# Interleaving the first gate and up units of the last feed-forward block over the contraction tiles, with both weight splits done before the pooled additions

A Trainium2 kernel in raw Bass, reviewed for correctness before it was run.

## The reference

~~~python
import numpy as np
import jax
import jax.numpy as jnp
from jax import lax
D_MODEL = 1024
BATCH = 1
SEQ = 512
DEPTH = 2
HEAD_DIM = 64
N_HEADS_A = D_MODEL // (2 * HEAD_DIM)
N_KV_GROUPS = 2
HEADS_PER_GROUP = N_HEADS_A // N_KV_GROUPS
A_WIDTH = N_HEADS_A * HEAD_DIM
KV_WIDTH = N_KV_GROUPS * HEAD_DIM
ROPE_DIM = HEAD_DIM // 4
ROPE_THETA = 500000.0
CMP_BLOCK = 32
CMP_STRIDE = 16
CMP_HIDDEN = 2 * HEAD_DIM
SEL_BLOCK = 64
SEL_TOPK = 16
WINDOW = 512
Q_CHUNK = 128
N_BRANCH = 3
CONV_WIDTH = 3
B_WIDTH = D_MODEL - A_WIDTH
P_IN = A_WIDTH + 6 * KV_WIDTH + N_BRANCH * N_HEADS_A + 3 * B_WIDTH
POOL_WINDOWS = (2, 4, 8, 16)
POOL_GROUP = D_MODEL // len(POOL_WINDOWS)
D_FF = 2816
N_EVEN = (DEPTH + 1) // 2
N_ODD = DEPTH // 2
EPS = 1e-6
NEG = -1e30
kernel_name = 'hybrid_nsa_shortconv_pool_macaron'
def rms_norm(x, g):
    xf = x.astype(jnp.float32)
    y = xf * lax.rsqrt(jnp.mean(xf * xf, axis=-1, keepdims=True) + EPS)
    return (y * g.astype(jnp.float32)).astype(x.dtype)
def swiglu(h, wg, wu, wd):
    return (jax.nn.silu(h @ wg) * (h @ wu)) @ wd
def rope_tables(pos):
    freqs = ROPE_THETA ** (-jnp.arange(0, ROPE_DIM, 2, dtype=jnp.float32) / ROPE_DIM)
    ang = pos.astype(jnp.float32)[..., None] * freqs
    return jnp.cos(ang), jnp.sin(ang)
def apply_partial_rope(x, cos, sin):
    half = ROPE_DIM // 2
    shp = cos.shape[:2] + (1,) * (x.ndim - 3) + (half,)
    c = cos.reshape(shp)
    s = sin.reshape(shp)
    xf = x.astype(jnp.float32)
    x1, x2, rest = xf[..., :half], xf[..., half:ROPE_DIM], xf[..., ROPE_DIM:]
    out = jnp.concatenate([x1 * c - x2 * s, x2 * c + x1 * s, rest], axis=-1)
    return out.astype(x.dtype)
def cmp_block_index(seq):
    n_cmp = (seq - CMP_BLOCK) // CMP_STRIDE + 1
    return np.arange(n_cmp)[:, None] * CMP_STRIDE + np.arange(CMP_BLOCK)[None, :]
def compress(kv, pos_emb, w1, w2, idx):
    bsz = kv.shape[0]
    blocks = kv[:, idx] + pos_emb[None, None, :, None, :]
    blocks = blocks.transpose(0, 1, 3, 2, 4).reshape(bsz, idx.shape[0], N_KV_GROUPS, CMP_BLOCK * HEAD_DIM)
    return jax.nn.gelu(blocks @ w1) @ w2
def masked_softmax(s, mask):
    return jax.nn.softmax(jnp.where(mask, s.astype(jnp.float32), NEG), axis=-1)
def nsa_core(q, kc, vc, ks, vs, kw, vw, gates, blk_end):
    bsz, seq = q.shape[0], q.shape[1]
    n_chunks = seq // Q_CHUNK
    n_sel = seq // SEL_BLOCK
    k_eff = min(SEL_TOPK, n_sel)
    scale = HEAD_DIM ** -0.5
    G, Hg, d = N_KV_GROUPS, HEADS_PER_GROUP, HEAD_DIM
    cmp_start = np.arange(blk_end.shape[0]) * CMP_STRIDE
    sel_start_np = np.arange(n_sel) * SEL_BLOCK
    overlap = jnp.asarray(((cmp_start[:, None] < sel_start_np[None, :] + SEL_BLOCK)
                           & (cmp_start[:, None] + CMP_BLOCK > sel_start_np[None, :])).astype(np.float32))
    sel_start = jnp.asarray(sel_start_np)
    blk_end_j = jnp.asarray(blk_end)
    ks_blocks = ks.reshape(bsz, n_sel, SEL_BLOCK, G, d).transpose(0, 3, 1, 2, 4)
    vs_blocks = vs.reshape(bsz, n_sel, SEL_BLOCK, G, d).transpose(0, 3, 1, 2, 4)
    kw_pad = jnp.pad(kw, ((0, 0), (WINDOW, 0), (0, 0), (0, 0)))
    vw_pad = jnp.pad(vw, ((0, 0), (WINDOW, 0), (0, 0), (0, 0)))
    gather_blocks = jax.vmap(jax.vmap(lambda blocks, ix: blocks[ix]))
    def chunk(args):
        c, q_c, g_c = args
        t = c * Q_CHUNK + jnp.arange(Q_CHUNK)
        s = jnp.einsum('bqghd,bngd->bghqn', q_c, kc) * scale
        valid = blk_end_j[None, :] <= t[:, None]
        p_cmp = masked_softmax(s, valid) * jnp.any(valid, axis=-1)[:, None].astype(jnp.float32)
        o_cmp = jnp.einsum('bghqn,bngd->bqghd', p_cmp.astype(vc.dtype), vc)
        imp = jnp.einsum('bghqn,nm->bgqm', p_cmp, overlap)
        cur = (t // SEL_BLOCK) * SEL_BLOCK
        forced = (sel_start[None, :] == cur[:, None]) | (sel_start[None, :] == 0)
        imp = jnp.where(sel_start[None, :] <= t[:, None], imp, -1.0)
        imp = jnp.where(forced, 1e4, imp)
        _, sel = lax.top_k(imp, k_eff)
        kg = gather_blocks(ks_blocks, sel)
        vg = gather_blocks(vs_blocks, sel).reshape(bsz, G, Q_CHUNK, k_eff * SEL_BLOCK, d)
        kpos = sel[..., None] * SEL_BLOCK + jnp.arange(SEL_BLOCK)
        mask_s = (kpos <= t[:, None, None]).reshape(bsz, G, 1, Q_CHUNK, k_eff * SEL_BLOCK)
        s = jnp.einsum('bqghd,bgqksd->bghqks', q_c, kg) * scale
        s = s.reshape(bsz, G, Hg, Q_CHUNK, k_eff * SEL_BLOCK)
        p = masked_softmax(s, mask_s)
        o_slc = jnp.einsum('bghqj,bgqjd->bqghd', p.astype(vg.dtype), vg)
        kwc = lax.dynamic_slice_in_dim(kw_pad, c * Q_CHUNK, WINDOW + Q_CHUNK, axis=1)
        vwc = lax.dynamic_slice_in_dim(vw_pad, c * Q_CHUNK, WINDOW + Q_CHUNK, axis=1)
        kpos_w = c * Q_CHUNK - WINDOW + jnp.arange(WINDOW + Q_CHUNK)
        diff = t[:, None] - kpos_w[None, :]
        mask_w = (diff >= 0) & (diff < WINDOW) & (kpos_w[None, :] >= 0)
        s = jnp.einsum('bqghd,bkgd->bghqk', q_c, kwc) * scale
        p = masked_softmax(s, mask_w)
        o_win = jnp.einsum('bghqk,bkgd->bqghd', p.astype(vwc.dtype), vwc)
        return g_c[..., 0:1] * o_cmp + g_c[..., 1:2] * o_slc + g_c[..., 2:3] * o_win
    q_chunks = q.reshape(bsz, n_chunks, Q_CHUNK, G, Hg, d).swapaxes(0, 1)
    g_chunks = gates.reshape(bsz, n_chunks, Q_CHUNK, G, Hg, N_BRANCH).swapaxes(0, 1)
    out = lax.map(chunk, (jnp.arange(n_chunks), q_chunks, g_chunks))
    return out.swapaxes(0, 1).reshape(bsz, seq, A_WIDTH)
def causal_shift(v, n):
    return jnp.pad(v, ((0, 0), (n, 0), (0, 0)))[:, :v.shape[1]]
def hybrid_mixer(h, positions, w_in, q_norm, k_norm, cmp_pos, cmp_w1, cmp_w2, conv_w, w_out):
    bsz, seq, _ = h.shape
    G, Hg, d = N_KV_GROUPS, HEADS_PER_GROUP, HEAD_DIM
    proj = h @ w_in
    sizes = [A_WIDTH] + [KV_WIDTH] * 6 + [N_BRANCH * N_HEADS_A] + [B_WIDTH] * 3
    q, kc, vc, ks, vs, kw, vw, gates, u, gate_b, gate_c = jnp.split(
        proj, np.cumsum(sizes)[:-1].tolist(), axis=-1)
    cos, sin = rope_tables(positions)
    q = apply_partial_rope(rms_norm(q.reshape(bsz, seq, G, Hg, d), q_norm), cos, sin)
    ks = apply_partial_rope(rms_norm(ks.reshape(bsz, seq, G, d), k_norm[1]), cos, sin)
    kw = apply_partial_rope(rms_norm(kw.reshape(bsz, seq, G, d), k_norm[2]), cos, sin)
    vs = vs.reshape(bsz, seq, G, d)
    vw = vw.reshape(bsz, seq, G, d)
    idx = cmp_block_index(seq)
    blk_end = idx[:, -1]
    kc = compress(kc.reshape(bsz, seq, G, d), cmp_pos[0], cmp_w1[0], cmp_w2[0], idx)
    vc = compress(vc.reshape(bsz, seq, G, d), cmp_pos[1], cmp_w1[1], cmp_w2[1], idx)
    cos_c, sin_c = rope_tables(positions[:, blk_end])
    kc = apply_partial_rope(rms_norm(kc, k_norm[0]), cos_c, sin_c)
    gates = jax.nn.sigmoid(gates.astype(jnp.float32)).reshape(bsz, seq, G, Hg, N_BRANCH).astype(h.dtype)
    o_a = nsa_core(q, kc, vc, ks, vs, kw, vw, gates, blk_end)
    v = gate_c * u
    y = conv_w[2] * v + conv_w[1] * causal_shift(v, 1) + conv_w[0] * causal_shift(v, 2)
    o_b = gate_b * y
    return jnp.concatenate([o_a, o_b], axis=-1) @ w_out
def pool_mixer(h, w, scale):
    seq = h.shape[1]
    hf = h.astype(jnp.float32)
    cs = jnp.concatenate([jnp.zeros_like(hf[:, :1]), jnp.cumsum(hf, axis=1)], axis=1)
    t = np.arange(seq)
    outs = []
    for gi, win in enumerate(POOL_WINDOWS):
        sl = slice(gi * POOL_GROUP, (gi + 1) * POOL_GROUP)
        lo = np.maximum(t + 1 - win, 0)
        cnt = jnp.asarray(np.minimum(t + 1, win).astype(np.float32))
        mean = (cs[:, 1:, sl] - cs[:, lo, sl]) / cnt[None, :, None]
        outs.append((mean - hf[..., sl]).astype(h.dtype) @ w[gi])
    return jnp.concatenate(outs, axis=-1) * scale
def setup_inputs(seed: int = 0) -> dict:
    key = jax.random.key(seed)
    ks = jax.random.split(key, 20)
    f32 = jnp.float32
    def nrm(k, shape, fan_in):
        return jax.random.normal(k, shape, f32) * (fan_in ** -0.5)
    def gain(k, shape):
        return 1.0 + 0.02 * jax.random.normal(k, shape, f32)
    x = jax.random.normal(ks[0], (BATCH, SEQ, D_MODEL), f32)
    positions = jnp.broadcast_to(jnp.arange(SEQ, dtype=jnp.int32), (BATCH, SEQ))
    return {
        'x': x,
        'positions': positions,
        'ffn_norm': gain(ks[1], (DEPTH, 2, D_MODEL)),
        'ffn_w_gate': nrm(ks[2], (DEPTH, 2, D_MODEL, D_FF), D_MODEL),
        'ffn_w_up': nrm(ks[3], (DEPTH, 2, D_MODEL, D_FF), D_MODEL),
        'ffn_w_down': nrm(ks[4], (DEPTH, 2, D_FF, D_MODEL), D_FF),
        'mix_norm': gain(ks[5], (DEPTH, D_MODEL)),
        'hyb_w_in': nrm(ks[6], (N_EVEN, D_MODEL, P_IN), D_MODEL),
        'hyb_q_norm': gain(ks[7], (N_EVEN, HEAD_DIM)),
        'hyb_k_norm': gain(ks[8], (N_EVEN, N_BRANCH, HEAD_DIM)),
        'hyb_cmp_pos': 0.02 * jax.random.normal(ks[9], (N_EVEN, 2, CMP_BLOCK, HEAD_DIM), f32),
        'hyb_cmp_w1': nrm(ks[10], (N_EVEN, 2, CMP_BLOCK * HEAD_DIM, CMP_HIDDEN), CMP_BLOCK * HEAD_DIM),
        'hyb_cmp_w2': nrm(ks[11], (N_EVEN, 2, CMP_HIDDEN, HEAD_DIM), CMP_HIDDEN),
        'hyb_conv_w': nrm(ks[12], (N_EVEN, CONV_WIDTH, B_WIDTH), CONV_WIDTH),
        'hyb_w_out': nrm(ks[13], (N_EVEN, A_WIDTH + B_WIDTH, D_MODEL), A_WIDTH + B_WIDTH),
        'pool_w': nrm(ks[14], (N_ODD, len(POOL_WINDOWS), POOL_GROUP, POOL_GROUP), POOL_GROUP),
        'pool_scale': 0.5 + 0.05 * jax.random.normal(ks[15], (N_ODD, D_MODEL), f32),
    }
def reference(x, positions, ffn_norm, ffn_w_gate, ffn_w_up, ffn_w_down, mix_norm,
              hyb_w_in, hyb_q_norm, hyb_k_norm, hyb_cmp_pos, hyb_cmp_w1, hyb_cmp_w2,
              hyb_conv_w, hyb_w_out, pool_w, pool_scale):
    for layer in range(DEPTH):
        h = rms_norm(x, ffn_norm[layer, 0])
        x = x + 0.5 * swiglu(h, ffn_w_gate[layer, 0], ffn_w_up[layer, 0], ffn_w_down[layer, 0])
        h = rms_norm(x, mix_norm[layer])
        i = layer // 2
        if layer % 2 == 0:
            x = x + hybrid_mixer(h, positions, hyb_w_in[i], hyb_q_norm[i], hyb_k_norm[i],
                                 hyb_cmp_pos[i], hyb_cmp_w1[i], hyb_cmp_w2[i],
                                 hyb_conv_w[i], hyb_w_out[i])
        else:
            x = x + pool_mixer(h, pool_w[i], pool_scale[i])
        h = rms_norm(x, ffn_norm[layer, 1])
        x = x + 0.5 * swiglu(h, ffn_w_gate[layer, 1], ffn_w_up[layer, 1], ffn_w_down[layer, 1])
    return x
_drawn_inputs = setup_inputs
def setup_inputs(seed=0):
    import zlib
    import numpy as np
    out = dict(_drawn_inputs(seed))
    spreads = {}
    factors = {'ffn_norm': 3.444,
     'hyb_q_norm': 8.0,
     'hyb_k_norm': 8.0,
     'hyb_cmp_pos': 8.0,
     'pool_scale': 8.0}
    for name, (base, spread) in spreads.items():
        noise = np.random.default_rng([zlib.crc32(name.encode()), seed]).standard_normal(out[name].shape)
        drawn = base * np.exp(spread * noise) if base else spread * noise
        out[name] = jnp.asarray(drawn.astype(out[name].dtype))
    for name, factor in factors.items():
        out[name] = (out[name] * factor).astype(out[name].dtype)
    return out
~~~

## The kernel before

This version passed the check below.

Parts that the change does not touch are left out, as marked.

~~~python
from contextlib import ExitStack
import numpy as np
import concourse.bass as bass
from concourse import mybir
F32 = mybir.dt.float32
F32R = mybir.dt.float32r
BF16 = mybir.dt.bfloat16
I32 = mybir.dt.int32
ALU = mybir.AluOpType
ACT = mybir.ActivationFunctionType
AX_X = mybir.AxisListType.X
P = 128
T = 512
D = 1024
KD = D // P
F = 2816
KF = F // P
KH2 = KF // 2
DH = 64
HEADS = 8
NQ = 4
NC = 31
NCP = 32
EPS = 1e-6
NEG = -1e30
TE = T + 16
PW = 2 * TE
COL_Q, COL_KC, COL_VC, COL_KS, COL_VS, COL_KW, COL_VW, COL_G = 0, 512, 640, 768, 896, 1024, 1152, 1280
COL_U = COL_G + 24
COL_GB = COL_U + 512
COL_GC = COL_GB + 512
U_FFN = {0: 0}
U_MIX = U_FFN[0] + 2 * KF + 2 * KD
U_W1 = U_MIX + 7
U_LOOP = U_W1 + 4
U_OUT = U_LOOP + 16
U_FFN[1] = U_OUT + KD
U_FFN[2] = U_FFN[1] + 2 * KF + 2 * KD
U_TAIL = U_FFN[2] + 2 * KF + 2 * KD - 4
U_GROUP = (U_TAIL + 2, U_TAIL + 4, U_TAIL + 6, U_TAIL + 7)
U_FFN[3] = U_TAIL + 8
U_END = U_FFN[3] + 2 * KF + 2 * KD
BLOCKS = [KD] * U_END
DMAS = [1] * U_END
# ... lines 45 to 55 left out
XG_OF = {version: version for version in range(6)}
WINDOWS = (2, 4, 8, 16)
BAND_AT = (0, 129, 260, 395)
N_BAND = 538
SUMS_OF = {1: 1, 2: 2, 3: 3, 5: 4}
LATE = NQ
COPY_ORDER = (0, 1, 4, 3, 2, 5, 6, 7)
FIRST_ORDER = (1, 0, 2, 3, 4, 5, 6, 7)
def tile_order(version):
    return [*range(LATE, KD - 1), *range(LATE), KD - 1] if version == 2 else [*range(KD)]
STATS = ["x0", "x1", "ks", "kw", "q0", "q1", "q2", "kc", "q3", "x2", "x3", "x4", "x5"]
AUX = ["gains", "rows", "pos", "rot_ks", "rot_kw", "t_vs", "t_vw", "t_gates", "rot_q0", "rot_q1", "rot_q2", "w2", "rot_kc",
       "t_vc", "rot_q3"]
LAST_P = 24
OUT_AFTER = ((0, 1), (2, 3), (4, 5), (6, 7))
OUT_PARTS = ((0, 2), (2, 4), (4, 6), (6, 7), (7, 8))
R_FFN, R_MIX, R_PSC, R_CONV, R_QN, R_KN, R_POS, N_ROWS = 0, 32, 48, 56, 68, 69, 72, 104
C_ID, C_ONE, C_BLK, C_ROT, C_MASK = 0, 128, 256, 384, 512
C_CMASK = 640
C_FREQ = 768
C_VALID = 769
N_CONST = 770
C_BAND = P
# ... lines 79 to 111 left out
PI_PARTS = circle_parts()
ROUND = 1.5 * 2.0 ** 23
# ... lines 114 to 117 left out
def build(nc, A, out):
    with ExitStack() as ctx:
        def sb(name, shape, dt=F32, where=ctx):
            return where.enter_context(nc.sbuf_tensor(name, shape, dt))
        def sem(name):
            return ctx.enter_context(nc.semaphore(name))
# ... lines 124 to 191 left out
        ps_s = ctx.enter_context(nc.psum_tensor("ps_s", [P, 4, T], F32))
        ps_y = ctx.enter_context(nc.psum_tensor("ps_y", [P, 2, T], F32))
        ps_stat = ctx.enter_context(nc.psum_tensor("ps_stat", [P, T], F32))
        ps_aux = ctx.enter_context(nc.psum_tensor("ps_aux", [P, T], F32))
# ... lines 196 to 301 left out
        freq = consts[:, C_FREQ:C_FREQ + 1]
        def tile_of(tensor, d):
            return tensor[:, bass.ds(d * T, T)]
        turned_banks = [ps_y[:, 0, :], ps_y[:, 1, :], ps_stat[:, :], ps_s[:, 3, :], ps_s[:, 1, :], ps_aux[:, :],
                        ps_y[:, 0, :], ps_y[:, 1, :]]
        squared_tokens = [work[:, 0, :], work[:, 1, :], *(scratch[:, i, :] for i in range(4)), rstd[:, :], cos_t[:, 0:T]]
# ... lines 308 to 311 left out
        def turned_parts(slot_):
            if slot_:
                return pt_b[:, 0, :], pt_b[:, 1, :]
            return xg_hi[:, 4 * T:8 * T], xg_lo[:, 4 * T:8 * T]
        def prob_of(s):
            if s % 4 < 2:
# ... lines 318 to 321 left out
        late_banks = [ps_stat[:, :], ps_y[:, 0, :], ps_y[:, 1, :], ps_aux[:, :]]
        z_banks = [[ps_s[:, b, :] for b in range(NQ)], late_banks]
        band_banks = [ps_s[:, 1, :], ps_s[:, 2, :], ps_s[:, 3, :], ps_aux[:, :], ps_stat[:, :], ps_y[:, 0, :], ps_y[:, 1, :],
                      ps_s[:, 1, :]]
        def band(g, b):
            width = min(T, b * P + P - 1 + WINDOWS[g]) - b * P
# ... lines 328 to 334 left out
        def _(sp):
# ... lines 336 to 339 left out
            def load(n, i, *parts):
                at_least(sp, lo_ready, n - 3 + 4 * i)
                for dst, src in parts:
                    sp.dma_start(dst, src).then_inc(raw_landed[n % 4], 16)
# ... lines 344 to 382 left out
            def load_bands():
                sp.wait_ge(unit_done, U_OUT + KD)
                sp.wait_ge(x_ready, 3 * KD)
                early = N_CONST + N_BAND
# ... lines 387 to 390 left out
            def load_tail():
                w = A["ffn_w_down"][1, 0]
                for n in range(U_TAIL, U_FFN[3]):
                    if n in U_GROUP:
                        load(n, 0, (raw[:, n % 4, 0:4 * P].rearrange("p (k f) -> p k f", k=2),
                                    blocks_of(A["pool_w"][0, U_GROUP.index(n)])))
                    else:
                        d, h = (KD - 2, n - U_TAIL) if n < U_TAIL + 2 else (KD - 1, (n - U_TAIL - 3) // 2)
                        load(n, 0, (slot(n, KH2), blocks_of(w[h * KH2 * P:(h + 1) * KH2 * P, d * P:(d + 1) * P])))
            load_ffn(0)
# ... lines 401 to 432 left out
        def _(pe):
            mm = nc.tensor.matmul
            def three(bank, hi, lo, x_hi, x_lo, first, last, **kw):
                mm(bank, hi, x_hi, start=first, stop=False, **kw)
                mm(bank, hi, x_lo, start=False, stop=False, **kw)
# ... lines 438 to 441 left out
            def total_stat(version):
                pe.wait_ge(ss_lo_ready, SUMS_OF[version])
                at_least(pe, ms_ready, STATS.index(f"x{version}"))
                mm(ps_stat[:, :], ones_r[:, :], ss_parts[:, 0, :], start=True, stop=False)
                mm(ps_stat[:, :], ones_r[:, :], ss_parts[:, 1, :], start=False, stop=True).then_inc(stat_done, 1)
            def first_unit():
                for place, k in enumerate(FIRST_ORDER):
                    if place == 2:
                        turn_x(NQ - 1, range(4, KD - 1))
                        for q in range(NQ):
                            turn_x(q, (KD - 1,))
                    hi, lo = (w[:, 0, k * P:(k + 1) * P] for w in (w_hi, w_lo))
                    pe.wait_ge(xg_hi_ready, place + 1)
                    if place == 0:
                        pe.wait_ge(hi_ready, 1)
                    mm(ps_s[:, 0, :], hi, tile_of(xg_hi, k), start=place == 0, stop=False)
                    pe.wait_ge(xg_lo_ready, place + 1)
                    mm(ps_s[:, 0, :], hi, tile_of(xg_lo, k), start=False, stop=False)
                    if place == 0:
                        pe.wait_ge(lo_ready, 1)
                    last_mm = mm(ps_s[:, 0, :], lo, tile_of(xg_hi, k), start=False, stop=place == KD - 1)
                last_mm.then_inc(unit_done, 1)
            def unit(n, i, bank, x_hi, x_lo, k0=0, first=True, last=True, version=None, midway=None):
                pe.wait_ge(lo_ready, n + 1 + 4 * i)
                order = range(BLOCKS[n]) if version is None else tile_order(version)
                for place, k in enumerate(order):
                    if midway and place == midway[0]:
                        midway[1]()
                    if version is not None:
                        pe.wait_ge(xg_lo_ready, KD * XG_OF[version] + place + 1)
                    last_mm = three(bank, w_hi[:, n % 2, k * P:(k + 1) * P], w_lo[:, n % 2, k * P:(k + 1) * P],
                                    tile_of(x_hi, k0 + k), tile_of(x_lo, k0 + k),
                                    first and place == 0, last and place == BLOCKS[n] - 1)
                last_mm.then_inc(unit_done, 1)
            def up(ffn, version, i, peeled):
                for u in range(4):
                    n, f = U_FFN[ffn] + u, 2 * i + u // 2
                    at_least(pe, up_scaled if u % 2 else gate_scaled, KF * ffn + f - 1)
                    fresh = peeled and u == 0
                    if peeled and version == 0:
                        if u == 0:
                            first_unit()
                            continue
                        if u >= 2:
                            pe.wait_ge(x_ready, COPY_ORDER.index(4 if u == 2 else 3) + 1)
                    stat_unit, stat_place = (2, 2) if version == 5 else (1, 4)
                    unit(n, i, ps_s[:, (u % 2) * 2 + u // 2, :], xg_hi, xg_lo, version=version if fresh else None,
                         midway=(stat_place, lambda: total_stat(version)) if peeled and u == stat_unit and version else None)
                    if peeled and version == 0:
                        if u == 2:
                            spread_rstd()
                            turn_rows()
                        if u == 3:
                            pe.wait_ge(aux_free, AUX.index("pos"))
                            pe.wait_ge(pos_ready, 1)
                            mm(ps_aux[:, :], ones[0:1, :], pos_f[0:1, :], start=True, stop=True).then_inc(aux_done, 1)
            def spread_rstd():
                pe.wait_ge(const_landed, 16)
                pe.wait_ge(diag_ready, 1)
                for q in range(NQ):
                    last_mm = mm(ps_stat[:, q * P:(q + 1) * P], ones, work2[:, q * P:(q + 1) * P], start=True, stop=True)
                last_mm.then_inc(stat_done, 1)
            def turn_rows():
                pe.wait_ge(rows_landed, 16 * 8)
                pe.wait_ge(x_ready, COPY_ORDER.index(5) + 1)
                nc.tensor.transpose(ps_aux[:, 0:N_ROWS], rows[:, :], ident[0:N_ROWS, 0:N_ROWS]).then_inc(aux_done, 1)
            def down(ffn, version_out, i, leaving=False):
                for u in range(4):
                    n, d, h = U_FFN[ffn] + 2 * KF + u, 2 * i + u // 2, u % 2
                    if h == 0:
                        pe.wait_ge(x_ready, KD * version_out + d - 1)
                    pe.wait_ge(act_lo_ready, KF * ffn + (h + 1) * KH2)
                    unit(n, i, ps_y[:, u // 2, :], act_hi, act_lo, k0=h * KH2, first=(h == 0), last=(h == 1))
                    if leaving:
                        for o in OUT_AFTER[u]:
                            leave(o)
            def leave(d):
                pe.wait_ge(x_ready, KD * 6 + d + 1)
                at_least(pe, out_copied, d - 3)
                for q in range(NQ):
                    t = nc.tensor.transpose(ps_s[:, d % 4, q * P:(q + 1) * P], x_t[:, d * T + q * P:d * T + (q + 1) * P],
                                            ident)
                t.then_inc(out_turned, 1)
            def run_ffn(ffn, version, version_out):
                up(ffn, version, 0, True)
                with pe.Fori(1, KF // 2) as i:
                    up(ffn, version, i, False)
                with pe.Fori(0, KD // 2 - (ffn >= 2)) as i:
                    down(ffn, version_out, i)
                if ffn == 3:
                    down(ffn, version_out, KD // 2 - 1, leaving=True)
            pe.wait_ge(ident_landed, 16)
            pe.wait_ge(gains_landed, 16)
            nc.tensor.transpose(ps_aux[:, 0:R_MIX], rows[0:R_MIX, :], ident[0:R_MIX, 0:R_MIX]).then_inc(aux_done, 1)
            def turn_x(q, tiles):
                pe.wait_ge(x_landed[NQ * (tiles[0] // 4) + q], 16)
                for d in tiles:
                    if d == 5 and q == 0:
                        pe.wait_ge(aux_free, 1)
                    if d >= 6 and q == 0:
                        pe.wait_ge(x_ready, COPY_ORDER.index(d - 6) + 1)
                    turned = nc.tensor.transpose(turned_banks[d][:, q * P:(q + 1) * P], x_in[:, q, d * P:(d + 1) * P], ident)
# ... lines 544 to 550 left out
            def project(n, i, p, **kw):
                at_least(pe, proj_scaled, p - 3 + 4 * i)
                unit(n, i, ps_y[:, 0, :] if p == LAST_P else ps_s[:, p % 4, :], xg_hi, xg_lo, **kw)
            def aux_start(name, i=0):
                pe.wait_ge(aux_free, AUX.index(name) + i)
# ... lines 556 to 570 left out
            def compress(c):
# ... lines 572 to 574 left out
                for h in range(2):
                    n = U_W1 + 2 * c + h
                    pe.wait_ge(lo_ready, n + 1)
                    for k in range(KD):
                        at = (h * KD + k) * 2 * NCP
                        b_hi, b_lo = (pt_b[:, c, part + at:part + at + 2 * NCP].unsqueeze(1).to_broadcast([P, 4, 2 * NCP])
                                      for part in (0, 2 * T))
                        last_mm = three(ps_s[:, p % 4, 0:8 * NCP],
                                        w_hi[:, n % 2, k * P:(k + 1) * P], w_lo[:, n % 2, k * P:(k + 1) * P],
                                        b_hi, b_lo, h == 0 and k == 0, h == 1 and k == KD - 1)
                    last_mm.then_inc(unit_done, 1)
            project(U_MIX, 0, 0, version=1)
            project(U_MIX + 1, 0, 1, midway=(2, lambda: total_stat(1)))
# ... lines 588 to 618 left out
            for c in range(2):
                pe.wait_ge(hid_lo_ready, c + 1)
                last_mm = three(ps_aux[:, c * 2 * NCP:(c + 1) * 2 * NCP], w2_hi[:, c, :], w2_lo[:, c, :],
                                hid_hi[:, c, :], hid_lo[:, c, :], True, True)
            last_mm.then_inc(aux_done, 1)
            def kc_stat():
                pe.wait_ge(head_sq, head_tiles("kc"))
# ... lines 626 to 637 left out
            def scores(j, s):
# ... lines 639 to 645 left out
                for br in range(2):
                    bank = ps_s[:, 2 * (s % 2) + br, :]
                    mm(bank[:, 0:wide], query, k_hi[:, br, g, 0:wide], start=True, stop=False)
                    mm(bank[:, c * P:width], ident_b[:, :], mask_b[:, 0:P], start=False, stop=False)
                    last_mm = mm(bank[:, 0:wide], query, k_lo[:, br, g, 0:wide], start=False, stop=True)
                last_mm.then_inc(qk_done, 1)
            def scores_c(j, g):
                pe.wait_ge(qp_lo_ready, 2 * j + g + 1)
                if g or not isinstance(j, int):
                    pe.wait_ge(c_pt_lo_ready, 2 * j + g)
                for c in range(NQ):
# ... lines 657 to 659 left out
                    mm(bank, ident_b[:, :], mask_b[:, P + c * NCP:P + (c + 1) * NCP], start=False, stop=False)
                    last_mm = mm(bank, query, kc_lo[:, g, :], start=False, stop=True)
                last_mm.then_inc(c_qk_done, 1)
            def turn_c(j, g):
                pe.wait_ge(c_p_scaled, 2 * j + g + 1)
# ... lines 665 to 676 left out
            def values(j, pair):
# ... lines 678 to 683 left out
                pe.wait_ge(c_pt_lo_ready, 2 * j + pair // 2 + 1)
                three(bank, vc_hi[:, :], vc_lo[:, :], ptc[:, 0, queries], ptc[:, 1, queries], True, False)
                for br in range(2):
                    for k in range(2 * half_pair + 2):
                        at = (br * 4 + k) * 2 * P
                        last_mm = three(bank, v_hi[:, br, k * P:(k + 1) * P], v_lo[:, br, k * P:(k + 1) * P],
                                        p_hi[:, at:at + 2 * P], p_lo[:, at:at + 2 * P],
                                        False, br == 1 and k == 2 * half_pair + 1)
                last_mm.then_inc(pv_done, 1)
            def attend(j, first=False, last=False):
                for s in range(8):
# ... lines 695 to 721 left out
            def from_conv(d):
                n = U_OUT + d
                at_least(pe, x_ready, KD * 2 + d - 1 if d > 1 else 0)
                pe.wait_ge(lo_ready, n + 1)
                for k in range(4, KD):
                    three(ps_s[:, 2 + d % 2, :], w_hi[:, n % 2, k * P:(k + 1) * P], w_lo[:, n % 2, k * P:(k + 1) * P],
                          tile_of(ob_hi, k - 4), tile_of(ob_lo, k - 4), k == 4, False)
            def from_attention(d):
                n = U_OUT + d
                for k in range(4):
                    last_mm = three(ps_s[:, 2 + d % 2, :], w_hi[:, n % 2, k * P:(k + 1) * P],
                                    w_lo[:, n % 2, k * P:(k + 1) * P],
                                    tile_of(xg_hi, k), tile_of(xg_lo, k), False, k == 3)
                last_mm.then_inc(unit_done, 1)
            from_conv(0)
            values(3, 3)
# ... lines 738 to 751 left out
            def mix(g, b, k):
                n, bank = U_GROUP[g], z_banks[g // 2][b][:, g % 2 * 2 * P:(g % 2 + 1) * 2 * P]
                token_hi, token_lo = (x[:, (2 * g + k) * T + b * P:(2 * g + k) * T + (b + 1) * P] for x in (xg_hi, xg_lo))
                w_h, w_l = (w[:, n % 2, k * 2 * P:(k + 1) * 2 * P] for w in (w_hi, w_lo))
                mm(bank, token_hi, w_h, start=k == 0, stop=False)
                mm(bank, token_hi, w_l, start=False, stop=False)
                return mm(bank, token_lo, w_h, start=False, stop=k == 1)
            def mix_group(g):
                pe.wait_ge(lo_ready, U_GROUP[g] + 1)
                pe.wait_ge(xg_lo_ready, KD * XG_OF[4] + 2 * g + 2)
                for b in range(NQ):
                    for k in range(2):
                        last_mm = mix(g, b, k)
                last_mm.then_inc(unit_done, 1)
            def token_sums():
                pe.wait_ge(ss_step, KD * 5)
                pe.wait_ge(sq_ready, KD * 4)
                for b in range(NQ):
                    mm(ps_aux[:, b:b + 1], ss[:, b * P:(b + 1) * P], one_col, start=True, stop=False)
                    last_mm = mm(ps_aux[:, b:b + 1], square_of(KD - 1)[:, b * P:(b + 1) * P], one_col, start=False, stop=True)
                last_mm.then_inc(stat_done, 1)
            def band_product(d):
                g, bank = d // 2, band_banks[d]
# ... lines 775 to 783 left out
                for b in range(NQ):
                    cols_ = band(g, b)
                    last_mm = mm(bank[:, b * P:b * P + cols_.shape[1]], z_t[:, b, d * P:(d + 1) * P], cols_, start=False,
                                 stop=b == NQ - 1)
                last_mm.then_inc(band_done, 1)
            last_down(U_TAIL, KD - 2, 0)
            last_down(U_TAIL + 1, KD - 2, 1)
# ... lines 791 to 793 left out
            last_down(U_TAIL + 5, KD - 1, 1)
            pe.wait_ge(lo_ready, U_GROUP[2] + 1)
            pe.wait_ge(xg_lo_ready, KD * XG_OF[4] + 6)
            pe.wait_ge(x_ready, KD * 4 + KD - 1)
            for b in range(NQ - 1):
# ... lines 799 to 802 left out
            token_sums()
            pe.wait_ge(lo_ready, U_GROUP[3] + 1)
            pe.wait_ge(xg_lo_ready, KD * XG_OF[4] + 7)
            for b in range(NQ - 1):
                mix(3, b, 0)
            pe.wait_ge(ms_ready, STATS.index("x4") + 1)
            mix(2, NQ - 1, 0)
            mix(2, NQ - 1, 1).then_inc(unit_done, 1)
            mix(3, NQ - 1, 0)
            pe.wait_ge(xg_lo_ready, KD * XG_OF[4] + 8)
            for b in range(NQ):
                mix(3, b, 1).then_inc(z_done if b < NQ - 1 else unit_done, 1)
            pe.wait_ge(band_landed, 16 * 3)
            pe.wait_ge(band_zeroed, 1)
# ... lines 817 to 820 left out
        def _(act):
            def copy(dst, src):
                return nc.scalar.copy(dst, src)
            def split(n, i=0):
                at_least(act, unit_done, n - 1 + 4 * i)
                act.wait_ge(raw_landed[n % 4], landed_by(n) + 16 * DMAS[n] * i)
                copy(w_hi[:, n % 2, 0:BLOCKS[n] * P], raw[:, n % 4, 0:BLOCKS[n] * P]).then_inc(hi_ready, 1)
            def xg_high(d, gain):
                nc.scalar.activation(tile_of(xg_hi, d), tile_of(x_t, d), ACT.Copy,
# ... lines 830 to 846 left out
            def up(ffn, b, i, first=False):
                for u in range(4):
# ... lines 849 to 857 left out
                    else:
                        act.wait_ge(a_ready, KF * ffn + f + 1)
                        copy(tile_of(act_hi, f), work[:, u // 2, :]).then_inc(act_hi_ready, 1)
            def down(ffn, version_out, gain, b, i, last=False):
                for u in range(4):
# ... lines 863 to 1011 left out
            def project_four(b, i):
                for u in range(4):
# ... lines 1014 to 1032 left out
                    if u == 3:
                        act.wait_ge(ob_ready, b + i + 1)
                        copy(tile_of(ob_hi, b + i), work2[:, :]).then_inc(ob_hi_ready, 1)
            with act.Fori(0, 3) as i:
                project_four(0, i)
# ... lines 1038 to 1097 left out
            for d in range(KD):
                split(U_OUT + d + 2)
                if d < KD - 1:
                    take_x(2, d, R_FFN + 8 if d >= LATE else None)
            act.wait_ge(unit_done, U_OUT + KD)
            for d in range(LATE):
                xg_high(d, R_FFN + 8)
# ... lines 1105 to 1110 left out
            def pooled(d):
                act.wait_ge(x_ready, KD * 5 + d + 1)
                xg_high(d, R_FFN + 24)
                nc.scalar.activation(sq_tiles[:, d, :], tile_of(x_t, d), ACT.Square).then_inc(sq_ready, 1)
            split(U_TAIL + 2)
            split(U_TAIL + 3)
# ... lines 1117 to 1123 left out
            act.wait_ge(x_ready, KD * 4 + KD)
            nc.scalar.activation(square_of(KD - 1), tile_of(x_t, KD - 1), ACT.Square).then_inc(sq_ready, 1)
            xg_high(KD - 1, R_MIX + KD)
            act.wait_ge(stat_done, STATS.index("x4") + 1)
# ... lines 1128 to 1140 left out
        def _(dve):
# ... lines 1142 to 1149 left out
            def split(n, i=0):
                dve.wait_ge(hi_ready, n + 1 + 4 * i)
                size = BLOCKS[n] * P
                tt(w_lo[:, n % 2, 0:size], raw[:, n % 4, 0:size], f32(w_hi[:, n % 2, 0:size]),
                   ALU.subtract).then_inc(lo_ready, 1)
            def sums_low(version):
                dve.wait_ge(ss_hi_ready, SUMS_OF[version])
# ... lines 1157 to 1162 left out
            def xg_low(version, d, gain):
                place = tile_order(2).index(d) if version == 2 else d
                dve.wait_ge(xg_hi_ready, KD * XG_OF[version] + place + 1)
                stt(tile_of(xg_lo, d), tile_of(x_t, d), cols[:, bass.ds(gain + d, 1)], f32(tile_of(xg_hi, d)),
                    ALU.mult, ALU.subtract).then_inc(xg_lo_ready, 1)
            def up(ffn, version, b, i, first=False):
                for u in range(4):
# ... lines 1170 to 1176 left out
                    else:
                        split(n + 2, i)
                        if first and u == 2 and version == 0:
                            positions()
                    dve.wait_ge(unit_done, n + 1 + 4 * i)
                    dve.wait_ge(root_ready, STATS.index(f"x{version}") + 1)
                    if u % 2 == 0:
                        tt(work[:, u // 2, :], ps_s[:, u // 2, :], rstd[:, :], ALU.mult).then_inc(gate_scaled, 1)
                    else:
                        a = work[:, u // 2, :]
                        tt(work2[:, :], ps_s[:, 2 + u // 2, :], rstd[:, :], ALU.mult).then_inc(up_scaled, 1)
                        dve.wait_ge(silu_ready, KF * ffn + f + 1)
                        dve.wait_ge(up_scaled, KF * ffn + f + 1)
                        tt(a, a, work2[:, :], ALU.mult).then_inc(a_ready, 1)
                        dve.wait_ge(act_hi_ready, KF * ffn + f + 1)
                        tt(tile_of(act_lo, f), a, f32(tile_of(act_hi, f)), ALU.subtract).then_inc(act_lo_ready, 1)
            def leave(d):
                dve.wait_ge(out_turned, d + 1)
                nc.vector.tensor_copy(out_rows[:, :, d * P:(d + 1) * P],
                                      ps_s[:, d % 4, :].rearrange("p (q f) -> p q f", q=NQ)).then_inc(out_copied, 1)
            def down(ffn, version_out, gain, b, i):
                for u in range(4):
# ... lines 1199 to 1201 left out
                    if u % 2:
                        dve.wait_ge(unit_done, n + 1 + 4 * i)
                        stt(tile_of(x_t, d), ps_y[:, u // 2, :], 0.5, tile_of(x_t, d), ALU.mult,
                            ALU.add).then_inc(x_ready, 1)
# ... lines 1206 to 1210 left out
            def copy_x(d):
                dve.wait_ge(x_turned, d + 1)
                nc.vector.tensor_copy(tile_of(x_t, d), turned_banks[d]).then_inc(x_ready, 1)
            def first_low(d):
                dve.wait_ge(xg_hi_ready, FIRST_ORDER.index(d) + 1)
                stt(tile_of(xg_lo, d), turned_banks[d] if d else tile_of(x_t, 0), cols[:, R_FFN + d:R_FFN + d + 1], f32(tile_of(xg_hi, d)),
                    ALU.mult, ALU.subtract).then_inc(xg_lo_ready, 1)
            def first_rstd():
                for d in COPY_ORDER[2:]:
# ... lines 1220 to 1271 left out
            def scaled(n, p, dst, src_rows=slice(0, P), i=0):
                dve.wait_ge(unit_done, n + 1 + 4 * i)
                bank = ps_y[:, 0, :] if p == LAST_P else ps_s[:, p % 4, :]
                tt(dst, bank[src_rows, :], rstd[src_rows, :], ALU.mult).then_inc(proj_scaled, 1)
# ... lines 1276 to 1295 left out
            def pairs_of(n, p, c):
                dve.wait_ge(unit_done, n + 1)
                e = prob[:, c, :].rearrange("p (g t) -> p g t", g=2)
                for g in range(2):
                    rows_ = slice(g * DH, (g + 1) * DH)
                    tt(e[0:DH, g, 0:T], ps_s[rows_, p % 4, :], rstd[rows_, :],
                       ALU.mult).then_inc(proj_scaled if g else pair_step, 1)
            def gelu_argument(c):
                n, p = U_W1 + 2 * c + 1, 7 + c
                x, arg = hid[:, 0, c, :], hid[:, 1, c, :]
                dve.wait_ge(unit_done, n + 1)
                tt(x, ps_s[:, p % 4, 0:2 * NCP], ones[:, 0:2 * NCP], ALU.mult).then_inc(proj_scaled, 1)
                dve.wait_ge(proj_scaled, p + 1)
                then(tt(arg, x, x, ALU.mult))
# ... lines 1310 to 1371 left out
            def project_four(b, i, extra=None):
# ... lines 1373 to 1377 left out
                for u in range(4):
# ... lines 1379 to 1405 left out
                    if u == 3:
                        rope(name, tile_of(qf, j), i)
                        if b:
                            maxima(0, 0)
# ... lines 1410 to 1416 left out
                        dve.wait_ge(ob_hi_ready, j + 1)
                        tt(tile_of(ob_lo, j), work2[:, :], f32(tile_of(ob_hi, j)), ALU.subtract).then_inc(ob_lo_ready, 1)
                    if extra and u == 0:
                        extra[0]()
# ... lines 1421 to 1450 left out
            def maxima(j, s):
# ... lines 1452 to 1454 left out
                dve.wait_ge(qk_done, 8 * j + s + 1)
                nc.vector.reduce_max(m[:, 8:10], ps_s[:, 2 * (s % 2):2 * (s % 2) + 2, 0:width], AX_X).then_inc(max_step, 1)
                dve.wait_ge(max_step, 8 * j + s + 1)
                ts(m[:, 0:2], m[:, 8:10], -DH ** -0.5, None, ALU.mult).then_inc(negmax_ready, 1)
# ... lines 1459 to 1492 left out
            def output_low(j, pair):
# ... lines 1494 to 1496 left out
                rows_, at = slice(g * DH, (g + 1) * DH), bass.ds(j * T + c * 2 * P, 2 * P)
                tt(xg_lo[rows_, at], ps_aux[rows_, c * 2 * P:(c + 1) * 2 * P], f32(xg_hi[rows_, at]),
                   ALU.subtract).then_inc(o_lo_ready, 1)
            def attend(j, first=False, last=False):
# ... lines 1501 to 1523 left out
                attend(j)
            attend(3, last=True)
            output_low(3, 2)
            probs_low(3, 7)
            output_low(3, 3)
            for d in range(KD):
                split(U_OUT + d + 2)
                dve.wait_ge(unit_done, U_OUT + d + 1)
                tt(tile_of(x_t, d), ps_s[:, 2 + d % 2, :], tile_of(x_t, d), ALU.add).then_inc(x_ready, 1)
                if LATE <= d < KD - 1:
                    xg_low(2, d, R_FFN + 8)
            for d in (*range(LATE), KD - 1):
                xg_low(2, d, R_FFN + 8)
            run_ffn(1, 2, 3, R_FFN + 16)
            run_ffn(2, 3, 4, R_MIX + KD)
            def add_down(n, d):
                dve.wait_ge(unit_done, n + 1)
                stt(tile_of(x_t, d), ps_y[:, d % 2, :], 0.5, tile_of(x_t, d), ALU.mult, ALU.add).then_inc(x_ready, 1)
            def scale_tokens(half, b):
                ts(z_t[:, b, half * T:(half + 1) * T], z_banks[half][b], rstd_t[:, b:b + 1], None,
                   ALU.mult).then_inc(z_by_dve, 1)
            def add_pooled(d):
                dve.wait_ge(band_done, d + 1)
                stt(tile_of(x_t, d), band_banks[d], cols[:, R_PSC + d:R_PSC + d + 1], tile_of(x_t, d), ALU.mult,
                    ALU.add).then_inc(x_ready, 1)
            split(U_TAIL + 2)
            add_down(U_TAIL + 1, KD - 2)
            split(U_TAIL + 3)
            xg_low(4, KD - 2, R_MIX + KD)
            split(U_TAIL + 4)
            split(U_TAIL + 5)
            split(U_TAIL + 6)
            add_down(U_TAIL + 5, KD - 1)
            split(U_TAIL + 7)
            xg_low(4, KD - 1, R_MIX + KD)
            dve.wait_ge(ms_ready, STATS.index("x4") + 1)
            nc.vector.reciprocal(rstd_t, root_t).then_inc(root_ready, 1)
            dve.wait_ge(root_ready, STATS.index("x4") + 1)
            for b in (1, 3):
                scale_tokens(0, b)
            dve.wait_ge(z_done, 2)
            scale_tokens(1, 1)
            dve.wait_ge(unit_done, U_TAIL + 8)
            scale_tokens(1, 3)
            split(U_TAIL + 8)
            for d in range(KD):
                add_pooled(d)
                xg_low(5, d, R_FFN + 24)
                if d == 3:
                    split(U_TAIL + 9)
            run_ffn(3, 5, 6, None)
        @block.gpsimd
        def _(pool):
            tt = nc.gpsimd.tensor_tensor
            ts = nc.gpsimd.tensor_scalar
            steps = [0]
            def then(ins):
                steps[0] += 1
                ins.then_inc(pool_step, 1)
                pool.wait_ge(pool_step, steps[0])
            def sums(version, tiles=KD):
                for d in range(tiles):
                    pool.wait_ge(sq_ready, KD * (version - 1) + d + 1)
                    if d == 0:
                        at_least(pool, stat_done, STATS.index(f"x{version}"))
                        nc.gpsimd.tensor_copy(ss[:, :], square_of(d)).then_inc(ss_step, 1)
                    else:
                        pool.wait_ge(ss_step, KD * version + d)
                        tt(ss[:, :], ss[:, :], square_of(d), ALU.add).then_inc(ss_step, KD - d if d == tiles - 1 else 1)
            def cosine(name, slot_, i=0):
                pool.wait_ge(gained, head_tiles(name) + i)
                at_least(pool, rope_ready, head_tiles(name) - 1 + i)
                tt(m1[:, :], work[:, slot_, :], cos_t[:, 0:T], ALU.mult).then_inc(m1_ready, 1)
            nc.gpsimd.memset(sin_t[:, T:TE], 0.0)
            then(nc.gpsimd.memset(cos_t[:, T:TE], 0.0))
            pool.wait_ge(aux_free, AUX.index("pos") + 1)
            for many in (1024.0, 1.0):
                then(ts(turns, ang, 1.0 / (2 * np.pi * many), ROUND, ALU.mult, ALU.add))
                then(ts(turns, turns, ROUND, None, ALU.subtract))
                for part in PI_PARTS:
                    then(ts(step_, turns, part * many, None, ALU.mult))
                    then(tt(ang, ang, step_, ALU.subtract))
            ts(ang, ang, 3.1415925, -3.1415925, ALU.min, ALU.max).then_inc(turn_ready, 1)
            sums(1)
            nc.gpsimd.memset(prob[:, :, :].rearrange("p c (g t) -> p c g t", g=2)[:, :, :, T - 1:TE], 0.0).then_inc(mix_zeroed, 1)
            pool.wait_ge(trig_ready, 3)
            def blocks(c):
                pool.wait_ge(proj_scaled, 3 + c)
                pool.wait_ge(odd_ready, c + 1)
                e = prob[:, c, :].rearrange("p (g m b e) -> p g b m e", g=2, b=8, e=2)
                dst = qf[:, c * 2 * T:(c + 1) * 2 * T].rearrange("p (j g n) -> p g j n", g=2, n=NCP)
                for g in range(2):
                    for a in range(2):
                        at = R_POS + 16 * c + 8 * a
                        tt(dst[:, g, 8 * a:8 * a + 8, :], e[:, g, :, a:a + NCP, 0],
# ... lines 1619 to 1638 left out
            cosine("q3", 0)
            pool.wait_ge(unit_done, U_OUT)
            for slot_ in range(2):
                for part in turned_parts(slot_):
# ... lines 1643 to 1653 left out
            sums(4, KD - 1)
            pool.wait_ge(xg_lo_ready, KD * XG_OF[5] + 4)
            pool.wait_ge(sq_ready, KD * 4 + 2)
            tt(ss[:, :], sq_tiles[:, 0, :], sq_tiles[:, 1, :], ALU.add).then_inc(ss_step, 2)
# ... lines 1658 to 1661 left out
_INS = ["x", "positions", "ffn_norm", "ffn_w_gate", "ffn_w_up", "ffn_w_down", "mix_norm", "hyb_w_in", "hyb_q_norm",
        "hyb_k_norm", "hyb_cmp_pos", "hyb_cmp_w1", "hyb_cmp_w2", "hyb_conv_w", "hyb_w_out", "pool_w", "pool_scale"]
def kernel(**inputs):
# ... lines 1665 to 1668 left out
    for name in _INS + ["consts"]:
        a = shape_constants() if name == "consts" else np.ascontiguousarray(inputs[name])
        arrays[f"in_{name}"] = a
        aps[name] = nc.dram_tensor(f"in_{name}", a.shape, mybir.dt.from_np(a.dtype), kind="ExternalInput").ap()
    out = nc.dram_tensor("out_0", (1, T, D), F32, kind="ExternalOutput").ap()
# ... lines 1674 to 1676 left out
~~~

## The change

The last feed-forward block receives its input tiles one at a time, as the pooled additions finish. Until now only its first gate unit ran tile by tile, and the matching up unit began after every tile had arrived. The new `first_pair` runs the gate and up products of each tile together, so the TensorEngine has six matmuls per arriving tile. To have both weight units ready, VectorE now splits `U_TAIL + 9` right after `U_TAIL + 8`, before the pooled additions.

~~~diff
--- before.py
+++ after.py
@@ -483,8 +483,12 @@
                             first_unit()
                             continue
                         if u >= 2:
                             pe.wait_ge(x_ready, COPY_ORDER.index(4 if u == 2 else 3) + 1)
+                    if peeled and version == 5 and u < 2:
+                        if u == 0:
+                            first_pair(n)
+                        continue
                     stat_unit, stat_place = (2, 2) if version == 5 else (1, 4)
                     unit(n, i, ps_s[:, (u % 2) * 2 + u // 2, :], xg_hi, xg_lo, version=version if fresh else None,
                          midway=(stat_place, lambda: total_stat(version)) if peeled and u == stat_unit and version else None)
                     if peeled and version == 0:
@@ -494,8 +498,17 @@
                         if u == 3:
                             pe.wait_ge(aux_free, AUX.index("pos"))
                             pe.wait_ge(pos_ready, 1)
                             mm(ps_aux[:, :], ones[0:1, :], pos_f[0:1, :], start=True, stop=True).then_inc(aux_done, 1)
+            def first_pair(n):
+                pe.wait_ge(lo_ready, n + 2)
+                for k in range(KD):
+                    pe.wait_ge(xg_lo_ready, KD * XG_OF[5] + k + 1)
+                    for m in range(2):
+                        last_mm = three(ps_s[:, 2 * m, :], w_hi[:, m, k * P:(k + 1) * P], w_lo[:, m, k * P:(k + 1) * P],
+                                        tile_of(xg_hi, k), tile_of(xg_lo, k), k == 0, k == KD - 1)
+                        if k == KD - 1:
+                            last_mm.then_inc(unit_done, 1)
             def spread_rstd():
                 pe.wait_ge(const_landed, 16)
                 pe.wait_ge(diag_ready, 1)
                 for q in range(NQ):
@@ -1565,13 +1578,12 @@
             scale_tokens(1, 1)
             dve.wait_ge(unit_done, U_TAIL + 8)
             scale_tokens(1, 3)
             split(U_TAIL + 8)
+            split(U_TAIL + 9)
             for d in range(KD):
                 add_pooled(d)
                 xg_low(5, d, R_FFN + 24)
-                if d == 3:
-                    split(U_TAIL + 9)
             run_ffn(3, 5, 6, None)
         @block.gpsimd
         def _(pool):
             tt = nc.gpsimd.tensor_tensor
~~~

## The check

The check is the build for the chip, then a run in the instruction-level simulator with its race detector on. The run must end, and the outputs must be finite and agree with the reference within bounds. The ways it can end:

A. it passes
B. a data race: two accesses to the same memory (SBUF, PSUM or DRAM) that nothing orders, a PSUM bank conflict among them
C. a semaphore race: a wait that different increments can meet, or an increment or clear that is not ordered with a wait and can change what the wait sees
D. deadlock or hang: instructions wait on each other for ever, whether the build finds the cycle, the simulator stops, or the run times out
E. NaN or inf turns up in an output or on the way
F. wrong values: finite, but they differ from the reference by more than the check allows
G. a read of memory that was never written or still holds another tile's data, or an access out of bounds
H. the build refuses the kernel: no space, an operand or instruction that the hardware rules do not allow, or a check of the builder such as low-precision accumulation
I. the chip stops the program with an error

## The review, before the run

**PSUM bank 2 (least trust).** `first_pair` writes `ps_s[:, 2 * m, :]`, so m=1 writes bank 2 during k=0. Its only waits so far are `lo_ready >= n + 2` and `xg_lo_ready >= KD * XG_OF[5] + 1`, that is 41.

Bank 2 is also `band_banks[1]`, which VectorE reads in `add_pooled(1)`. VectorE's order is:
- `split(219)` and `split(220)`
- `add_pooled(0)`
- `xg_low(5, 0)`, which raises `xg_lo_ready` to 41
- `add_pooled(1)`, which reads `ps_s[:, 2, :]`

The release for k=0 is therefore given before the read of bank 2 is issued. Both `lo_ready` increments are earlier still. The band products precede `first_pair` in PE order. Of these, only product 7 reuses a pooled bank, `ps_s[:, 1, :]`, and that needs just `add_pooled(0)`. Nothing visible makes PE wait for `x_ready` 42.

The m=1, k=0 matmul has `start` true, so it overwrites the pooled sums. The Trainium skill's page "PSUM — Partial Sum Buffer" lists a TensorE write against a VectorE read of one bank and quadrant as a collision. In time, three 512-column matmuls into bank 0 come first, so the accesses may not overlap, but no semaphore orders them.

Before the change, bank 2 was first written by unit 220, after unit 219 had waited for all eight `xg_lo` tiles. That covered `add_pooled(1)`. From k=1 the new code is covered too, so only k=0 is exposed.

**Bank 0.** It holds `z_banks[0][0]` and is no band bank. Its contents are scaled into `z_t` before the band products need them. Safe.

**Weight slots.** The unit numbers are U_MIX 60, U_W1 67, U_LOOP 71, U_OUT 87, U_FFN[1] 95, U_FFN[2] 155, U_TAIL 211, U_FFN[3] 219. Both splits write slot `n % 2`, so gate unit 219 is in slot 1 and up unit 220 in slot 0.

`first_pair` reads `w_hi[:, m, ...]`, so m=0 puts the up weights in the gate bank 0, and m=1 puts the gate weights in bank 2. VectorE still treats bank 0 as the gate and bank 2 as the up value. Feature tile 0 becomes silu(up)·gate. That is 128 of 2816 features with gains near 3.4, so a run that reached the comparison should be wrong by far more than rounding.

**Deadlock.** VectorE's `split(220)` now waits for `hi_ready >= 221` before `add_pooled(0)`. ScalarE's `pooled(0)` waits for `x_ready` 41, which `add_pooled(0)` gives. If ScalarE splits 220 only after some `pooled(d)`, this is a cycle. Those ScalarE lines are left out and unchanged, and the two splits may well precede its loop. This is the main open doubt.

ScalarE's own guard for 220 is `unit_done >= 219`. The last `mix(3, b, 1)` supplies it, and VectorE has already waited for it.

**Counts.** `unit_done` still gets one increment each for 219 and 220, in PE order. `lo_ready >= 221` is exactly both splits. Unit 221's split needs `unit_done` 220, which now comes at the end of the pair, and nothing inside the pair needs it.

The `up_scaled` guard for u=1 now follows the writes. Its target of 65 was reached long before.

**Reuse of w_lo.** Slot 0 was last read by unit 218. VectorE waits `unit_done >= U_TAIL + 8`, which is 219, before `split(219)`. Safe.

**Statistics.** `total_stat(5)` stays in unit u=2 at place 2, after the pair. Its bank and waits are unchanged.

**Shapes and accumulation.** Both banks are full 512-column groups with their own start at k=0 and stop at k=7. Interleaving groups in different banks is legal. No unwritten read appears.

**Order of failure.** The unordered bank access arises inside the run. The swapped operands show only when outputs are compared.

Chances: A 1, B 68, C 2, D 11, E 1, F 14, G 1, H 1, I 1.
Forecast: B.

## The result

The version failed with a data race.

~~~text
PsumBankConflict: PSUM bank conflict (core 0): PE WRITE(ps_s) and the earlier DVE READ(ps_s) both use PSUM bank 2, partitions 0-31, and nothing orders them: the earlier instruction is DVE instruction #958 and engine PE is only synchronized with DVE instructions through #957. Two engines may not access one 2048-byte PSUM bank within the same 32-partition quadrant at the same time, reads included and whether or not their bytes overlap (here partitions 0-127 on DVE and 0-127 on PE): the bank is one single-ported RAM per partition and the hardware does not arbitrate. On trn2 the NEFF runs to completion and NRT reports TRAINIUM_NC_ERROR_TYPE_PSUM_COLLISION (NRT_EXEC_COMPLETED_WITH_ERR, code 1004), a colliding read can return corrupted data and a colliding Activation or DVE write is mostly dropped; measured for every pairing of a PE write, an Activation read or write and a DVE read or write in one block, clean across quadrants and across banks. Order the two with a semaphore wait, or put them on different banks. (neuron-cc's scheduler fences such pairs, in a pass concourse does not run; Tile serializes the accesses to each PSUM bank.)
Prior Instruction I-7475 : DVE TensorScalarPtr wait:S[band_done]>=2 out=[dt.float32@x_t_set+512:[[4096, 128], [1, 512]]] in=[dt.float32@ps_s_set+1024:[[2048, 128], [1, 512]], dt.float32@cols_set+49:[[104, 128], [1, 1]], dt.float32@x_t_set+512:[[4096, 128], [1, 512]]] op0=AluOpType.mult reverse0=False op1=AluOpType.add reverse1=False apply_transpose=False is_tensor_scalar_addr=False is_scalar_tensor_tensor=True is_tensor_tensor_scan=False negate_second_output=False  update:S[x_ready]++1
Current Instruction I-3791 :  PE Matmult out=[dt.float32@ps_s_set+1024:[[2048, 128], [1, 512]]] in=[dt.float32r@xg_hi_set:[[4096, 128], [1, 512]], dt.float32r@w_hi_set+1408:[[2816, 128], [1, 128]]] start_tensor_calc=True stop_tensor_calc=False tile_size=(128, 128) tile_position=(0, 0) 
~~~

## The repair

A later version passed the same check. Against the failing version:

~~~diff
--- before.py
+++ after.py
@@ -495,22 +495,23 @@
                         if u == 2:
                             spread_rstd()
                             turn_rows()
                         if u == 3:
                             pe.wait_ge(aux_free, AUX.index("pos"))
                             pe.wait_ge(pos_ready, 1)
                             mm(ps_aux[:, :], ones[0:1, :], pos_f[0:1, :], start=True, stop=True).then_inc(aux_done, 1)
             def first_pair(n):
                 pe.wait_ge(lo_ready, n + 2)
+                pe.wait_ge(x_ready, KD * 5 + 2)
                 for k in range(KD):
                     pe.wait_ge(xg_lo_ready, KD * XG_OF[5] + k + 1)
                     for m in range(2):
-                        last_mm = three(ps_s[:, 2 * m, :], w_hi[:, m, k * P:(k + 1) * P], w_lo[:, m, k * P:(k + 1) * P],
+                        last_mm = three(ps_s[:, 2 * m, :], w_hi[:, (n + m) % 2, k * P:(k + 1) * P], w_lo[:, (n + m) % 2, k * P:(k + 1) * P],
                                         tile_of(xg_hi, k), tile_of(xg_lo, k), k == 0, k == KD - 1)
                         if k == KD - 1:
                             last_mm.then_inc(unit_done, 1)
             def spread_rstd():
                 pe.wait_ge(const_landed, 16)
                 pe.wait_ge(diag_ready, 1)
                 for q in range(NQ):
                     last_mm = mm(ps_stat[:, q * P:(q + 1) * P], ones, work2[:, q * P:(q + 1) * P], start=True, stop=True)
                 last_mm.then_inc(stat_done, 1)
~~~

## Which parts matter

Each of these was run through the same check:

- only the part of the repair at lines 504 to 504 (from `for k in range(KD):`) of the failing version: failed with a data race ("RaceCondition: Single-core race (core 0) / WRITE(w_hi) without proper synchronization with prior op READ(w_hi) which is PE instruction #6678, but this WRITE is only synchronized with PE instructions through #6676. / Prior Instruction I-3842 :  PE Matmult out=[dt.float32@ps_s_set+1024:[[2048, 128], [1, 512]]] in=[dt.float32r@xg_lo_set+3584:[[4096, 128], [1, 512]], dt.float32r@w_hi_set+2304:[[2816, 128], [1, 128]]] start_tensor_calc=False stop_tensor_calc=False tile_size=(128, 128) tile_position=(0, 0) ")
- only the part of the repair at lines 507 to 507 (from `last_mm = three(ps_s[:, 2 * m, :], w_hi[:, m, k * P:(k + 1) * P], w_lo`) of the failing version: failed with a data race, as before

## Why

**The fault the tool reported.** `first_pair` computes two units side by side, and its second unit writes PSUM bank 2 during the first tile:

`last_mm = three(ps_s[:, 2 * m, :], w_hi[:, m, k * P:(k + 1) * P], ...)`

With m=1 and k=0 the output is `ps_s[:, 2, :]`. That bank is also `band_banks[1]`, which VectorE reads in `add_pooled(1)`.

The only waits in `first_pair` before the write are `lo_ready` at `n + 2` and, for k=0, `xg_lo_ready` at `KD * XG_OF[5] + 1`. VectorE's code order is both splits, `add_pooled(0)`, `xg_low(5, 0)`, `add_pooled(1)`. The release for k=0 comes from `xg_low(5, 0)`, the instruction just before the read.

The message agrees term by term. The earlier instruction waits `band_done>=2`, writes `x_t_set+512` and reads `ps_s_set+1024`, so it is `add_pooled(1)`. It is DVE #958, and PE is synchronized through #957, which in code order is `xg_low(5, 0)`. The matmul has `xg_hi_set` with no offset (k=0), output `ps_s_set+1024` (bank 2) and `start_tensor_calc=True`.

In the version before, bank 2 was first written by the unit after the gate unit. The gate unit had already waited for all eight `xg_lo` tiles, which covered the read. Interleaving removed that implied order.

**The second fault.** U_FFN[3] is 219, which is odd. Both splits write slot `n % 2`, so the gate weights (219) lie in slot 1 and the up weights (220) in slot 0. `w_hi[:, m, ...]` reads them the wrong way round. The first message shows it too: the write to bank 2, the up bank, uses `w_hi_set+1408`, the start of slot 1.

The swap also breaks slot reuse. ScalarE's split of unit 221 overwrites slot 1 after `at_least(act, unit_done, n - 1 + 4 * i)`, that is `unit_done` 220. The m=0 group gives 220 at k=7, while m=1 still has three matmuls to run on slot 1.

The partial run reports this. The unordered read is the second of those three: `xg_lo_set+3584` is tile 7, and `w_hi_set+2304` is 1408 + 7·128, slot 1 at k=7. It is PE #6678, and the write is ordered only through #6676, the last matmul of m=0. The excerpt does not name the writing engine; that it is ScalarE's split of unit 221 is read from the code.

**The repair.** Two changes do separate work, and the runs of parts show that both are needed.

- `pe.wait_ge(x_ready, KD * 5 + 2)` waits for 42, the value `add_pooled(1)` gives on completion. It cures the bank conflict. Alone, it left the race on `w_hi`.
- `(n + m) % 2` puts gate weights in the m=0 group and up weights in the m=1 group. Slot 1 is then read for the last time by the matmul that raises `unit_done` to 220, which is what the next split waits for. Alone, it failed with the data race as before.

Both are real orderings or real addresses, not ways round the checker. Moving `split(U_TAIL + 9)` ahead of the pooled additions is no fault by itself: the repair keeps it and passes, so it makes no deadlock. It did help to expose bank 2: by the code, at its old place after `xg_low(5, 3)` it would have made the `lo_ready` wait at `n + 2` cover `add_pooled(1)` as well; that is not run.

**Not settled.** No run of a version with swapped slots reached the comparison, so the numerical error from exchanging gate and up is not run. Placing the `x_ready` wait only before the m=1 matmul at k=0 would give the same order for bank 2; that is not run.

## On a chip

Yes, both faults can do harm. The Trainium skill's "PSUM — Partial Sum Buffer" page says a TensorE write and a VectorE read that meet in one bank and quadrant end the run with status 1004, with wrong data read; whether they would meet in time here is not shown. By the code, the swapped slots would also exchange gate and up for feature tile 0 whatever the timing, and a split could overwrite slot 1 under the last matmuls.

## The review in hindsight

The review named the right letter and cause. The deciding step was to list VectorE's order and see that `xg_low(5, 0)` releases k=0 before `add_pooled(1)` reads bank 2. It also found the exchanged weight slots from the odd unit number.

One step went wrong: "Unit 221's split needs `unit_done` 220, which now comes at the end of the pair, and nothing inside the pair needs it." Value 220 is given by the m=0 group, with the m=1 group of k=7 still to come. The review had just shown that this group reads slot 1, which unit 221's split overwrites.

It assumed that a swapped slot costs only values and wrote "The swapped operands show only when outputs are compared." The printed `at_least(act, unit_done, n - 1 + 4 * i)`, set beside `w_hi[:, m, ...]`, showed a second data race, which the partial run then reported.

## What to carry to other kernels

When two units that ran in turn are interleaved, list again what the first unit's waits covered for the second: for each bank the second writes, check that some wait before the write still covers that bank's last reader. A release given just before the read does not cover it.
Derive double-buffer slots from the unit number, not from the position in the pair. A wrong slot can be more than a value error, because the release for rewriting that slot counts the unit that should have been its last reader.
